# A change to a kernel

A Trainium2 kernel in raw Bass. Each change is traced through the code before it is run; then its result is given, and at the end why.

## The inputs

From the reference program:

~~~python
D_MODEL = 1024
BATCH = 1
SEQ = 512
DEPTH = 1
DEC_BATCH = 8
DEC_SEQ = 8
PAST_LEN = 4096
PAGE_SIZE = 128
CHUNK = 128
A_GROUPS = 4
A_WIDTH = 1024
A_GDIM = A_WIDTH // A_GROUPS
DN_HEADS = 8
DN_KDIM = 128
DN_VDIM = 128
DN_QK = DN_HEADS * DN_KDIM
DN_V = DN_HEADS * DN_VDIM
DN_CONV_CH = 2 * DN_QK + DN_V
CONV_W = 4
DN_CHUNK = 64
N_GROUPS = 4
EXP_PER_GROUP = 8
N_EXPERTS = N_GROUPS * EXP_PER_GROUP
TOP_K = 2
D_EXPERT = 256
N_MOD = 6
EPS = 1e-6
IN_SIZES = (A_WIDTH, A_WIDTH, DN_CONV_CH, DN_V, DN_HEADS, DN_HEADS, D_MODEL, D_MODEL)
IN_WIDTH = A_WIDTH * 2 + DN_CONV_CH + DN_V + DN_HEADS * 2 + D_MODEL * 2
kernel_name = 'hybrid_gmlp_gdn_hmoe_step'
~~~

The reference program's inputs, by name, type and shape:

~~~text
x_prompt: float32 [1, 512, 1024]
x_sample: float32 [8, 8, 1024]
c_prompt: float32 [1, 1024]
c_sample: float32 [8, 1024]
state_conv: float32 [1, 8, 3, 3072]
state_delta: float32 [1, 8, 8, 128, 128]
w_ada: float32 [1, 1024, 6144]
b_ada: float32 [1, 6144]
norm1: float32 [1, 1024]
norm2: float32 [1, 1024]
w_in: float32 [1, 1024, 8208]
conv_w: float32 [1, 4, 3072]
a_log: float32 [1, 8]
dt_bias: float32 [1, 8]
dn_norm: float32 [1, 128]
ln_v_w: float32 [1, 1024]
ln_v_b: float32 [1, 1024]
w_s: float32 [1, 4, 128, 128]
b_s: float32 [1, 4, 128]
w_pa: float32 [1, 1024, 1024]
w_pb: float32 [1, 1024, 1024]
w_o: float32 [1, 1024, 1024]
w_rg: float32 [1, 1024, 4]
b_rg: float32 [1, 4]
w_re: float32 [1, 1024, 32]
b_re: float32 [1, 32]
w_e_gate: float32 [1, 4, 8, 1024, 256]
w_e_up: float32 [1, 4, 8, 1024, 256]
w_e_down: float32 [1, 4, 8, 256, 1024]
final_norm: float32 [1024]
~~~

## The kernel

This version passes the check below. Parts that the changes do not touch are left out, as marked.

~~~python
import math
import numpy as np
import concourse.bass as bass
from concourse import mybir
from contextlib import ExitStack, contextmanager
F32 = mybir.dt.float32
BF16 = mybir.dt.bfloat16
I32 = mybir.dt.int32
U32 = mybir.dt.uint32
U16 = mybir.dt.uint16
ALU = mybir.AluOpType
ACT = mybir.ActivationFunctionType
AX = mybir.AxisListType
D = 1024
KC = D // 128
SEQ = 512
NB, NS = 8, 8
TOK = SEQ + NB * NS
HALF = TOK // 2
NT = 5
# ... lines 21 to 23 left out
NG, NE, KTOP, DE = 4, 32, 2, 256
# ... lines 25 to 29 left out
def tile_cols(t):
    return slice(128 * t, 128 * t + ROWS[t])
def load_ada_half(sp, w_ada, i, h, to, arrived):
    for b in range(2):
        col = D * b + 512 * h
# ... lines 35 to 42 left out
        def add(name, w, col, width=GW):
# ... lines 44 to 57 left out
    def load(self, sp, n, free=None):
# ... lines 59 to 99 left out
def build_constants(nc, m, step):
    g = nc.gpsimd
    def keep(ap, pattern, base, mult, op=ALU.is_ge, fill=0.0):
        step(g.affine_select(out=ap, in_=ap, compare_op=op, fill=fill, base=base, pattern=pattern,
                             channel_multiplier=mult))
    for kind, (n, b) in enumerate(((128, 128), (64, NS))):
# ... lines 106 to 116 left out
def phase_front(nc, m, ins, outs, st, psum):
    with ExitStack() as ctx:
# ... lines 119 to 121 left out
        c9 = sb("c9", [9, D])
# ... lines 123 to 131 left out
        xt = sb("xt", [128, NT, D])
        T = nc.alloc_sbuf_tensor_at("zu_T", [128, 4, 4, HALF], F32, offset=xt_at)
        sq = sb("x_sq", [128, D])
        ss = sb("x_ss", [128, NT])
        rs = sb("x_rs", [128, NT])
        vn = sb("vn", [128, NT, D])
        lnw, lnb = sb("lnw", [128, D]), sb("lnb", [128, D])
# ... lines 139 to 149 left out
        S = nc.alloc_sbuf_tensor_at("zu_S", [128, 2, 4, 128], F32, offset=srow_at)
# ... lines 151 to 160 left out
        bst, mvd, rsd, vsc, vnd = sem("v_stats"), sem("mv_done"), sem("v_rstd_done"), sem("v_scaled"), sem("vn_done")
# ... lines 162 to 175 left out
        with nc.Block() as block:
# ... lines 177 to 204 left out
            def _(pool):
# ... lines 206 to 213 left out
                g.memset(ss[:, :], 1.0).then_inc(init, 1)
# ... lines 215 to 217 left out
                for t in range(NT):
                    pool.wait_ge(xsq, t + 1)
                    q = rs[:, t:t + 1]
                    g.tensor_scalar(q, ss[:, t:t + 1], 1.0 / D, EPS, ALU.mult, ALU.add).then_inc(xstep, 1)
# ... lines 222 to 225 left out
                g.tensor_scalar(rstd[:, :], mv[:, :, 1], EPS, None, ALU.add).then_inc(rsd, 1)
                pool.wait_ge(rsd, 1)
                g.tensor_tensor(rstd[:, :], rstd[:, :], m.half[:, 0:NT], ALU.pow).then_inc(rsd, 1)
# ... lines 229 to 237 left out
            def _(act):
# ... lines 239 to 241 left out
                for t in range(4):
                    act.dma_start(xt[:, t, :], ins["x_prompt"][0, tile_cols(t), :]).then_inc(xloaded[t], 16)
# ... lines 244 to 250 left out
                for t in range(NT):
# ... lines 252 to 254 left out
                    a.activation(sq[0:ROWS[t], :], xt[0:ROWS[t], t, :], ACT.Square, accum_out=ss[0:ROWS[t], t:t + 1]).then_inc(xsq, 1)
                    if t == 0:
                        act.wait_ge(init, 2)
                        for q in range(4):
                            act.dma_start(bada[32 * q:32 * q + 9, 0:4].rearrange("p (h k) c -> p h (k c)", h=2),
                                          ins["b_ada"][0, D * (q // 2):D * (q // 2) + D].rearrange("(h x n) -> x h n", h=2, x=2)[q % 2].partition_broadcast(9)).then_inc(bloaded, 16)
# ... lines 261 to 271 left out
                for i, (j, t) in enumerate(ZV_ORDER):
# ... lines 273 to 297 left out
            def _(pe):
# ... lines 299 to 349 left out
                def zv_half(t, h):
                    if t == 2 and h == 0:
                        pe.wait_ge(xev, 5)
                    for c in range(4 * h, 4 * h + 4):
                        if t == 0:
                            pe.wait_ge(hod if c % 2 else hev, c // 2 + 1)
                        last = te.matmul(psum[:, zv_bank(t), :], m.hT[:, c, tile_cols(t)], zv0[:, c, :], start=c == 0, stop=c == KC - 1)
# ... lines 357 to 368 left out
                for i, (j, t) in enumerate(ZV_ORDER):
# ... lines 370 to 373 left out
                    elif i == 5:
# ... lines 375 to 377 left out
                        for c in range(KC):
                            for k, w in enumerate((zv0, zv1)):
                                last = te.matmul(psum[zv_rows(k, 4), k, :], m.hT[:, c, tile_cols(4)], w[:, c, :],
                                                 start=c == 0, stop=c == KC - 1, tile_position=(0, 64 * k))
                        last.then_inc(vmm, 2)
                    else:
                        pe.wait_ge(vev, i - 1)
                        for c in range(KC):
                            last = te.matmul(psum[:, zv_bank(i), :], m.hT[:, c, tile_cols(t)], zv1[:, c, :], start=c == 0, stop=c == KC - 1)
# ... lines 387 to 440 left out
                for c in range(KC):
# ... lines 442 to 444 left out
                    for t in range(4):
                        te.matmul(psum[:, c % 2, tile_cols(t)], vn[:, t, cs], wmT[:, c // 2, :], start=True, stop=True)
                    te.matmul(psum[:, 6 + c % 2, 0:64], vn[0:64, 4, cs], wmTn[:, c // 2, :], start=True, stop=True).then_inc(smm, 1)
            @block.vector
            def _(dve):
# ... lines 450 to 460 left out
                def keep_x(t):
                    dve.wait_ge(xtr, t + 1)
                    b = 2 + 2 * (t % 2)
                    v.tensor_copy(m.hT[:, :, tile_cols(t)].rearrange("p (a c) t -> p a c t", a=2),
# ... lines 465 to 580 left out
                dve.wait_ge(rsd, 2)
# ... lines 582 to 625 left out
def phase_mid(nc, m, ins, outs, st, psum):
    with ExitStack() as ctx:
# ... lines 628 to 660 left out
        S = at("S", [128, H, 128], 0, start=ring1)
# ... lines 662 to 712 left out
        qT = lambda t, hh: qkvT[:, hh, tile_cols(t)]
        kT = lambda t, hh: qkvT[:, H + hh, tile_cols(t)]
        vT = lambda t, hh: qkvT[:, 2 * H + hh, tile_cols(t)]
# ... lines 716 to 720 left out
        on_of = lambda t, g: qkvT[0:ROWS[t], hs(g), tile_cols(t)] if t < NEW else qkvT[0:64, hs(g), 0:128]
# ... lines 722 to 752 left out
        with nc.Block() as block:
# ... lines 754 to 818 left out
            def _(pool):
                p = nc.gpsimd
                p.memset(wba[:, :, :], 0.0).then_inc(init, 1)
                p.memset(m.ss[:, :, :], 1.0).then_inc(init, 1)
# ... lines 823 to 839 left out
                def gates():
                    pool.wait_ge(qsq, 8)
                    pool.wait_ge(aprep, 8)
                    sk = m.ss[:, :, H:2 * H]
# ... lines 844 to 852 left out
                def scales():
                    pool.wait_ge(qsq, 16)
                    step(p.tensor_scalar(rr[:, :, H:2 * H], m.ss[:, :, 0:H], EPS, None, ALU.add))
# ... lines 856 to 907 left out
            def _(act):
# ... lines 909 to 922 left out
                def square(n):
# ... lines 924 to 926 left out
                    for t in range(4):
                        cs = slice(128 * t, 128 * t + 128)
                        a.activation(sqb[:, cs], psum[:, 4, cs], ACT.Square, accum_out=m.ss[:, t, CH[n]:CH[n] + 1])
                    a.activation(sqn[:, :], psum[0:64, 5, 0:128], ACT.Square, accum_out=m.ss[0:64, 4, CH[n]:CH[n] + 1]).then_inc(qsq, 1)
# ... lines 931 to 1113 left out
            def _(pe):
                te = nc.tensor
                def qk_transposes(n):
# ... lines 1117 to 1119 left out
                    for t in range(NT):
                        last = te.transpose(psum[0:ROWS[t], 4 + t // 4, 128 * (t % 4):128 * (t % 4) + 128], qkvT[:, CH[n], tile_cols(t)], m.ident[:, :])
# ... lines 1122 to 1135 left out
                def between(n):
# ... lines 1137 to 1144 left out
                    if n == 2:
                        pe.wait_ge(baev, 1)
                        pe.wait_ge(init, 10)
                        for t in range(NT):
                            last = te.matmul(psum[0:ROWS[t], 6, 16 * t:16 * t + 16], baT[:, tile_cols(t)], sel[:, :], start=True, stop=True)
# ... lines 1150 to 1389 left out
                for g in G2:
                    pe.wait_ge(sd[g], 4)
                    for h in range(4):
# ... lines 1393 to 1396 left out
                        for b in range(4):
                            for part, x in enumerate((kxp(hh), qxp(hh))):
# ... lines 1399 to 1436 left out
            def _(dve):
# ... lines 1438 to 1611 left out
                def gate(t):
                    rows = ROWS[t]
                    for g in G2:
                        dve.wait_ge(otr[g], t + 1)
                        z = zzT[:, hs(g), tile_cols(t)]
# ... lines 1617 to 1689 left out
LONE = NE // 2
LONE_AT = 8
FIXED = NE // 2 + 1
STEPS = (NE + OVER_BLOCKS) // 2
LAST = FIXED - 1
GU_BUFS, WD_BUFS = 3, 4
BIG = 1e30
ROUTE_CONST = 64
ORDER = (0, 4, 1, 2, 3)
POS = {t: p for p, t in enumerate(ORDER)}
PROWS = [ROWS[t] for t in ORDER]
# ... lines 1701 to 1708 left out
class Region:
    def __init__(self, nc, offset):
        self.nc, self.offset = nc, offset
    def __call__(self, name, shape, dt=F32):
        x = self.nc.alloc_sbuf_tensor_at(name, shape, dt, offset=self.offset)
        size = 2 if dt == BF16 else 4
        for n in shape[1:]:
            size *= n
        self.offset += -(-size // 32) * 32
        return x
def expert_memory(nc, m):
    ring = m.ring_base
    weights = lambda name, offset: nc.alloc_sbuf_tensor_at(name, [128, 2, 2, KC, DE], F32, offset=offset)
    rows = lambda name, offset: nc.alloc_sbuf_tensor_at(name, [128, 2, 2, D], F32, offset=offset)
    m.spare = (ring + 49152, ring + 83968)
    base = m.merge_base = m.q_base
    m.gu = [weights("w_gate_up0", ring + 51200), weights("w_gate_up1", ring + 16384),
# ... lines 1726 to 1729 left out
    tail = Region(nc, base + 96448)
    m.iota, m.rc, m.rcb = tail("iota", [128, 128]), tail("route_const", [128, ROUTE_CONST]), tail("route_const_bf", [128, 312], BF16)
    m.slots = tail("slot_numbers", [128, 128])
    assert tail.offset <= base + 99520
    m.x2 = Region(nc, base + 99520)("x2", [128, NT, D])
class Routing:
    def __init__(self, nc, m, sem):
        small = Region(nc, m.spare[0] + 1152)
        self.gmax, self.gsum, self.gx = small("gmax", [128, NT]), small("gsum", [128, NT]), small("gx", [128, NT, NG])
        self.gone, self.pen, self.mx = small("gone", [128, NT, NG]), small("pen", [128, NT, NG]), small("mx", [128, NT])
        self.mv, self.both = small("mv", [128, 2, NT]), small("both", [128, NT, NE], BF16)
        self.v = small("slot_value", [128, 2, NT])
        assert small.offset <= m.spare[0] + 2048
        self.em = Region(nc, m.spare[1] + 4096)("em", [128, NT, NE])
        keep = Region(nc, m.merge_base + 49152)
        self.ones, self.const = keep("ones_row", [128, 128]), keep("logit_const", [128, 36])
        self.one = keep("one", [128, 2, NT, NE])
        assert keep.offset <= m.merge_base + 51200
        work = Region(nc, m.merge_base + 51200)
        self.prod = work("prod", [128, 2, NT, NE])
        self.onehot_slot = work("onehot_slot", [128, 2, NT, 128], BF16)
        self.parts = work("pair_parts", [128, 2, 2, NT, NE // 2], BF16)
        assert work.offset <= m.merge_base + 59392
        work = Region(nc, m.merge_base + 59392)
        self.onehot_step, self.count = work("onehot_step", [128, 2, NT, NE // 2], BF16), work("count_u", [128, NE], U32)
        self.step, self.chosen, self.counted, self.hot, self.tabled = (sem(n) for n in (
            "r_dve", "r_chosen", "r_counted", "r_onehot", "r_tabled"))
        self.split = sem("r_parts")
        self.table_done, self.weight_logits = sem("table_done"), sem("r_weight_logits")
        self.n = 0
        self.strict, self.onesb, self.odd = m.rcb[:, 0:128], m.rcb[:, 128:256], m.rcb[:, 276:308]
        self.low = m.rcb[:, 256:266].rearrange("p (k t) -> p k t", k=2)
        self.high = m.rcb[:, 266:276].rearrange("p (k t) -> p k t", k=2)
def choose_experts(nc, dve, m, r, lo, hi, part):
    v = nc.vector
    n = hi - lo
    at = slice(lo, hi)
    def step(i):
        r.n += 1
        i.then_inc(r.step, 1)
        dve.wait_ge(r.step, r.n)
    bc = lambda x, k: x.unsqueeze(2).broadcast_to([128, n, k])
    tt = lambda out, a, b, op: step(v.tensor_tensor(out, a, b, op))
    glog, elog = m.logits[:, at, 0:NG], m.logits[:, at, NG:36].rearrange("p t (g e) -> p t g e", g=NG)
    gmax, gone, pen, mx, em = r.gmax[:, at], r.gone[:, at, :], r.pen[:, at, :], r.mx[:, at], r.em[:, at, :]
    def first_of(out, k):
        tt(out, out, m.rc[:, 0:k].unsqueeze(1).broadcast_to([128, n, k]), ALU.mult)
# ... lines 1777 to 1788 left out
    tt(one, em, bc(mv, NE), ALU.is_equal)
    first_of(one, NE)
    if part == 1:
        v.tensor_tensor(r.both[:, at, :], r.one[:, 0, at, :], one, ALU.add).then_inc(r.chosen, 1)
def split_pairs(nc, dve, m, r, lo, hi):
    v = nc.vector
    at, shape = slice(lo, hi), [128, 2, hi - lo, NE // 2]
    one = r.one[:, :, at, :].rearrange("p k t (s u) -> p k t s u", u=2)
    for k in range(2):
        last = v.tensor_tensor(r.onehot_step[:, k, at, :], one[:, k, :, :, 0], one[:, k, :, :, 1], ALU.add)
    last.then_inc(r.split, 1)
    dve.wait_ge(r.split, 1 if lo == 0 else 2)
    for x, part in enumerate((r.high, r.low)):
        for k in range(2):
            last = v.tensor_tensor(r.parts[:, x, k, at, :], r.onehot_step[:, k, at, :],
                                   part[:, k, at].unsqueeze(2).broadcast_to([128, hi - lo, NE // 2]), ALU.mult)
def slot_rows_of(nc, dve, m, r, lo, hi, counts):
# ... lines 1806 to 1812 left out
    for k in range(2):
        i = v.tensor_tensor(r.prod[:, k, at, :], r.one[:, k, at, :], counts.rearrange("p (t e) -> p t e", e=NE), ALU.mult)
# ... lines 1815 to 1824 left out
def merge_programs(nc, m, ins, st, psum, sem):
    sb = lambda offset, name, shape, dt=F32: Region(nc, m.merge_base + offset)(name, shape, dt)
# ... lines 1827 to 1831 left out
    ss, rstd = sb(96256, "x2_ss", [128, NT + 1]), sb(96288, "x2_rstd", [128, NT])
    wr = Region(nc, m.spare[0])("w_router", [128, KC, 36])
    S = sb(51200, "S_weights", [128, 2, 3, 4, 128])
    Th = sb(63488, "T_h", [128, 3, 4, HALF])
    wo1 = sb(63488, "w_o_second", [128, KC, GW])
    modp = sb(79872, "mod_prompt", [128, 3, D])
    n2 = sb(92160, "norm2b", [128, D])
    junk = sb(18432, "x2_sq_out", [128, D], BF16)
    xs = sb(20480, "x2_step", [128, 2, GW])
    h2 = sb(24576, "h2", [128, 2, D])
    modn = sb(51200, "mod_new", [128, 3, D])
    h2T = Region(nc, m.spare[1])("h2T", [128, KC, 128])
# ... lines 1844 to 1847 left out
    omm, oev, x2d, sc2 = sem("o_mm"), sem("o_ev"), sem("x2_done"), sem("sc2_done")
    xsq, rsd, hsc, h2d, h2tr, h2ev, h2st = (sem(n) for n in ("x2_sq", "x2_rs", "h2_scaled", "h2_done", "h2_tr", "h2T_done", "h2_stored0"))
    h2st = [h2st, sem("h2_stored1")]
    lmm, ld, o1ld, rconst = sem("logit_mm"), sem("logit_done"), sem("w_o_second_loaded"), sem("route_consts")
    x2st = sem("x2_stored")
    m.merged = dict(h2d=h2d, h2tr=h2tr, h2st=h2st, ld=ld, x2st=x2st)
    xwd, x4tr, shd, cmm, cd = sem("last_tile_scaled"), sem("last_tile_tr"), sem("shift_row"), sem("const_mm"), sem("const_done")
    r = m.routing = Routing(nc, m, sem)
    END = NT - 1
    first = st.at["ga0"]
    mod = lambda p: modn if ORDER[p] == 4 else modp
    PAIRS = 14
    tile_of = lambda i: i // 2 + 1
    gate = lambda i: tile_of(i) % 2 == 0
    gev_after = lambda i: 4 + 2 * sum(gate(k) for k in range(i + 1))
    mev_after = lambda i: sum((0 if gate(k) else 2 if tile_of(k) < 4 else 4) for k in range(i + 1))
    mixer = lambda q: m.aT if q < 4 else m.zzT
    half = token_half
    n0, n1 = (lambda j: slice(128 * j, 128 * j + 128)), (lambda j: slice(256 + 128 * j, 384 + 128 * j))
    def sync(sp):
        st.load(sp, first + 2, (gev, 4))
        for q in range(1, 7):
            st.load(sp, first + 2 + q, (prod, 14 * q))
            if q == 6:
                sp.dma_start(wo1[:, :, :], ins["w_o"][0][:, GW:].rearrange("(c p) n -> p c n", p=128)).then_inc(o1ld, 16)
        sp.wait_ge(prod, 7 * PAIRS)
        load_gate_up(sp, m, ins, 0, (0, 1))
        sp.wait_ge(win, 7 * PAIRS)
# ... lines 1876 to 1887 stand in the diff
        load_down(sp, m, ins, 2, (4, 5))
        sp.wait_ge(h2d, NT)
        sp.wait_ge(h2tr, END)
# ... lines 1891 to 1897 stand in the diff
        p.memset(m.logits[:, :, :], 0.0).then_inc(init, 1)
        n = [0]
        def step(i):
            n[0] += 1
            i.then_inc(rconst, 1)
            pool.wait_ge(rconst, n[0])
        route_constants(nc, m, step)
        pool.wait_ge(prod, 84)
        pool.dma_start(wr[:, :, 0:NG], ins["w_rg"][0].rearrange("(c p) n -> p c n", p=128)).then_inc(rld, 16)
        pool.dma_start(wr[:, :, NG:36], ins["w_re"][0].rearrange("(c p) n -> p c n", p=128)).then_inc(rld, 16)
        pool.dma_start(m.rbias[:, 0:NG], ins["b_rg"][0].partition_broadcast(128)).then_inc(rld, 16)
        pool.dma_start(m.rbias[:, NG:36], ins["b_re"][0].partition_broadcast(128)).then_inc(rld, 16)
        pool.wait_ge(prod, 7 * PAIRS)
        p.memset(r.ones[:, :], 1.0).then_inc(init, 1)
        for t in range(NT):
            pool.wait_ge(xsq, t + 1)
            q = rstd[:, t:t + 1]
            p.tensor_scalar(q, ss[:, t:t + 1], 1.0 / D, EPS, ALU.mult, ALU.add).then_inc(rsd, 1)
# ... lines 1916 to 1925 stand in the diff
        for t in range(4):
            act.dma_start(m.x2[:, t, :], ins["x_prompt"][0, tile_cols(t), :]).then_inc(xld, 16)
        act.dma_start(m.x2[0:64, 4, :], ins["x_sample"].rearrange("b s d -> (b s) d")).then_inc(xld, 16)
        act.wait_ge(m.delta0_late, 32)
        act.dma_start(modp[:, :, :], m.mod_dram[0, 2 * D:5 * D].partition_broadcast(128)).then_inc(mld, 16)
        act.dma_start(n2[:, :], ins["norm2"][0].partition_broadcast(128)).then_inc(mld, 16)
        w0 = st.ring[:, first % 2]
        for n in range(4):
            a.activation(sg[:, n, :].rearrange("p (a t) -> p a t", a=6), w0[:, 0:6, 128 * n:128 * n + 96], ACT.Sigmoid).then_inc(gev, 1)
        for i in range(PAIRS):
            j, u = i % 2, tmp[:, i % 2]
            act.wait_ge(prod, 7 * i + 1)
            if i >= 2:
                act.wait_ge(win, 7 * (i - 1))
                act.wait_ge(gev, gev_after(i - 2))
                act.wait_ge(mev, mev_after(i - 2))
            a.copy(u[:, 0, :], psum[:, 7 * i % 8, 0:HALF]).then_inc(p1d, 1)
            if not gate(i):
                continue
            act.wait_ge(mev, mev_after(i))
# ... lines 1946 to 1950 left out
        for b in range(NB):
            act.dma_start(modn[NS * b:NS * b + NS], m.mod_dram[1 + b, 2 * D:5 * D].partition_broadcast(NS)).then_inc(nld, 16)
            act.dma_start(modn[64 + NS * b:64 + NS * b + NS, 0, :], m.mod_dram[1 + b, 2 * D:3 * D].partition_broadcast(NS)).then_inc(nld, 16)
# ... lines 1954 to 1958 left out
        def square(p):
# ... lines 1960 to 1963 left out
            a.activation(junk[0:rows, :], m.x2[0:rows, ORDER[p], :], ACT.Square, accum_out=ss[0:rows, p:p + 1]).then_inc(xsq, 1)
        def square_half(j):
            cols = slice(GW * j, GW * j + GW)
            act.wait_ge(x2d, 2 * END + j + 1)
            act.wait_ge(xsq, END + j)
            a.activation(junk[:, cols], m.x2[:, ORDER[END], cols], ACT.Square, accum_out=ss[:, END + j:END + j + 1]).then_inc(xsq, 1)
        def store_h2(p):
            act.wait_ge(h2d, p + 1)
            act.dma_start(m.h2_dram[tile_cols(ORDER[p]), :], h2[0:PROWS[p], p % 2, :]).then_inc(h2st[p % 2], 16)
        def keep_h2T(p):
            rows = PROWS[p] + (PROWS[p] == 64)
            act.wait_ge(h2tr, p + 1)
            if p:
                act.wait_ge(lmm, p)
            a.copy(h2T[:, :, 0:rows].rearrange("p (a c) t -> p a c t", a=2),
                   psum[:, 4:6, :].rearrange("p a (c t) -> p a c t", t=128)[:, :, :, 0:rows]).then_inc(h2ev, 1)
        def keep_half(j):
            act.wait_ge(x4tr, j + 1)
            act.wait_ge(lmm, END)
            a.copy(h2T[:, 4 * j:4 * j + 4, :].rearrange("p c t -> p (c t)"), psum[:, 4 + j, :]).then_inc(h2ev, 1)
        square(0)
        for p in range(1, END):
            store_h2(p - 1)
            keep_h2T(p - 1)
            square(p)
        store_h2(END - 1)
        keep_h2T(END - 1)
# ... lines 1991 to 1996 stand in the diff
        te = nc.tensor
        def product(i, k, w, x):
            n = 7 * i + k
            if n >= 8 and (n - 8) % 7 == 0:
                pe.wait_ge(p1d, (n - 8) // 7 + 1)
            elif n >= 8:
                pe.wait_ge(win, 7 * ((n - 8) // 7) + (0, 2, 1, 5, 4, 6, 7)[(n - 8) % 7])
            for c in range(4):
                last = te.matmul(psum[:, n % 8, 0:HALF], w[:, c, :], x[:, c, :], start=c == 0, stop=c == 3)
            last.then_inc(prod, 1)
        for i in range(PAIRS):
            q, j = tile_of(i), i % 2
            if j == 0:
                w = st.wait(pe, first + q)
            X = m.hT if gate(i) else mixer(q)
            T = Th if gate(i) else Taz
            product(i, 0, w[:, 0:4, n0(j)], half(X, 0, 0))
            product(i, 1, w[:, 4:8, n0(j)], half(X, 1, 0))
            pe.wait_ge(sd, 4 * i + 4)
# ... lines 2016 to 2028 left out
        def o_half(p, j, cs):
            tile, i = ORDER[p], 2 * p + j
            if i >= 4 and cs[0] == 0:
                pe.wait_ge(oev, i - 3)
            for c in cs:
                last = te.matmul(psum[:, i % 4, :], mT[:, c, tile_cols(tile)], wo[j][:, c, :], start=c == 0, stop=c == KC - 1)
            if cs[-1] == KC - 1:
                last.then_inc(omm, 1)
        def o_new(p):
            for c in range(KC):
                for j in range(2):
                    last = te.matmul(psum[64 * j:64 * j + 64, (2 * p + j) % 4, :], mT[:, c, tile_cols(4)], wo[j][:, c, :],
                                     start=c == 0, stop=c == KC - 1, tile_position=(0, 64 * j))
            last.then_inc(omm, 2)
# ... lines 2043 to 2053 left out
        def last_transposes(j):
            pe.wait_ge(xwd, j + 1)
            pe.wait_ge(h2ev, END)
            for c in range(4):
                last = te.transpose(psum[:, 4 + j, 128 * c:128 * c + 128], h2[:, END % 2, GW * j + 128 * c:GW * j + 128 * c + 128], m.ident[:, :])
# ... lines 2059 to 2072 left out
        three = lambda x: x.unsqueeze(1).broadcast_to([x.shape[0], 3, NE])
        two = lambda x: x.unsqueeze(1).broadcast_to([x.shape[0], 2, NE])
        cut = lambda x: x.rearrange("p (t e) -> p t e", e=NE)
        both = r.both
        def early_counts():
            pe.wait_ge(r.chosen, 1)
            pe.wait_ge(oev, 8)
            te.matmul(cut(psum[:, 2, 0:96]), r.onesb, three(r.odd), start=True, stop=False)
            te.matmul(psum[:, 2, 0:32], r.strict, both[:, 0, :], start=False, stop=False)
            te.matmul(psum[:, 2, 32:64], r.strict[0:64, :], both[0:64, 1, :], start=False, stop=False)
            te.matmul(psum[:, 2, 64:96], r.strict, both[:, 2, :], start=False, stop=False)
            te.matmul(cut(psum[:, 2, 32:96]), r.onesb, two(both[:, 0, :]), start=False, stop=False)
            te.matmul(psum[:, 2, 64:96], r.onesb[0:64, :], both[0:64, 1, :], start=False, stop=True).then_inc(r.counted, 1)
            te.matmul(cut(psum[:, 3, 0:96]), r.onesb, three(both[:, 0, :]), start=True, stop=False)
            te.matmul(cut(psum[:, 3, 0:96]), r.onesb[0:64, :], three(both[0:64, 1, :]), start=False, stop=False)
            te.matmul(cut(psum[:, 3, 0:96]), r.onesb, three(both[:, 2, :]), start=False, stop=False)
            te.matmul(cut(psum[:, 3, 0:64]), r.onesb, two(r.odd), start=False, stop=False)
# ... lines 2090 to 2095 left out
        def table(lo, hi):
            pe.wait_ge(r.hot, 1 if lo == 0 else 2)
            for p in range(lo, hi):
                rows = PROWS[p]
                for k in range(2):
                    for x in range(2):
                        last = te.matmul(psum[:, 2, 128:144], r.onehot_slot[0:rows, k, p, :], r.parts[0:rows, x, k, p, :],
                                         start=p == k == x == 0, stop=p == END and k == x == 1)
            if hi == NT:
                last.then_inc(r.tabled, 1)
        whole = range(KC)
        o_half(0, 0, whole)
        o_half(0, 1, whole)
        o_new(1)
        h2_transposes(0)
        o_half(2, 0, range(0, 2))
        logits(0)
        o_half(2, 0, range(2, KC))
        for p in range(2, NT):
            if p > 2:
                o_half(p, 0, whole)
            h2_transposes(p - 1)
            if p == 3:
# ... lines 2119 to 2126 stand in the diff
        last_transposes(1)
        logits(END, range(4, KC))
        late_counts()
        table(EARLY_POS, NT)
    def vector(dve):
        v = nc.vector
        t3 = lambda x: x.rearrange("p (a t) -> p a t", a=2)
        def sums(i):
            j, o = i % 2, S[:, i % 2]
            w = st.wait(dve, first + tile_of(i))
            if i >= 2:
                dve.wait_ge(prod, 7 * (i - 1))
            w11, w12, w21, w22 = w[:, 0:4, n0(j)], w[:, 4:8, n0(j)], w[:, 0:4, n1(j)], w[:, 4:8, n1(j)]
            v.tensor_tensor(o[:, 0], w21, w22, ALU.add).then_inc(sd, 1)
            dve.wait_ge(sd, 4 * i + 1)
            v.tensor_tensor(o[:, 1], o[:, 0], w11, ALU.subtract).then_inc(sd, 1)
            v.tensor_tensor(w21, w11, w21, ALU.subtract).then_inc(sd, 1)
            dve.wait_ge(sd, 4 * i + 2)
            v.tensor_tensor(o[:, 2], w12, o[:, 1], ALU.subtract).then_inc(sd, 1)
        sums(0)
# ... lines 2147 to 2210 left out
        def residual(p, j):
            i, tile, rows = 2 * p + j, ORDER[p], PROWS[p]
            dve.wait_ge(omm, i + 1)
# ... lines 2214 to 2216 left out
            x = m.x2[0:rows, tile, GW * j:GW * j + GW]
            v.tensor_tensor(x, x, xs[0:rows, j, :], ALU.add).then_inc(x2d, 1)
        def second_norm(p):
            rows = PROWS[p]
            dve.wait_ge(rsd, 2 * p + 2)
# ... lines 2222 to 2225 left out
            v.scalar_tensor_tensor(h, m.x2[0:rows, ORDER[p], :], rstd[0:rows, p:p + 1], mod(p)[0:rows, 2, :], ALU.mult, ALU.mult).then_inc(hsc, 1)
            dve.wait_ge(hsc, p + 1)
            v.tensor_tensor(h, h, mod(p)[0:rows, 1, :], ALU.add).then_inc(h2d, 1)
        def scaled(j):
            cols = slice(GW * j, GW * j + GW)
            if j == 0:
                dve.wait_ge(h2tr, END - 1)
                dve.wait_ge(h2st[END % 2], 16 * (END // 2))
            dve.wait_ge(x2d, 2 * END + j + 1)
            v.tensor_tensor(h2[:, END % 2, cols], m.x2[:, ORDER[END], cols], modp[:, 2, cols], ALU.mult).then_inc(xwd, 1)
# ... lines 2236 to 2243 left out
        add_logits(0)
        second_norm(1)
        residual(2, 0)
        add_logits(1)
        residual(2, 1)
        second_norm(2)
        residual(3, 0)
        dve.wait_ge(cmm, 1)
        v.tensor_copy(r.const[:, :], psum[:, 7, 64:100]).then_inc(cd, 1)
        add_logits(2)
        residual(3, 1)
        dve.wait_ge(ld, 3)
        choose_experts(nc, dve, m, r, 0, EARLY_POS, 0)
        second_norm(3)
        choose_experts(nc, dve, m, r, 0, EARLY_POS, 1)
        residual(END, 0)
        scaled(0)
        split_pairs(nc, dve, m, r, 0, EARLY_POS)
        add_logits(3)
# ... lines 2263 to 2269 stand in the diff
        dve.wait_ge(lmm, NT)
        dve.wait_ge(cd, 1)
        v.scalar_tensor_tensor(m.logits[:, END, :], psum[:, 6 + END % 2, 0:36], rstd[:, END:], r.const[:, :], ALU.mult, ALU.add).then_inc(ld, 1)
        dve.wait_ge(ld, NT)
        choose_experts(nc, dve, m, r, EARLY_POS, NT, 0)
        choose_experts(nc, dve, m, r, EARLY_POS, NT, 1)
        split_pairs(nc, dve, m, r, EARLY_POS, NT)
        slot_rows_of(nc, dve, m, r, EARLY_POS, NT, psum[:, 3, 0:64])
        v.tensor_tensor(m.w[:, :, 1], r.mv[:, 1, :], r.mv[:, 0, :], ALU.subtract).then_inc(r.weight_logits, 1)
        v.tensor_tensor(r.gx[:, :, :], m.logits[:, :, 0:NG], r.gmax[:, :].unsqueeze(2).broadcast_to([128, NT, NG]), ALU.subtract).then_inc(r.weight_logits, 1)
        v.tensor_scalar(r.count[:, :], psum[:, 3, 64:96], -1.0, 0.0, ALU.add, ALU.max)
        dve.wait_ge(r.tabled, 1)
        v.tensor_scalar(m.pairs[:, 0:NE // 2], psum[:, 2, 128:144], -1.0, EMPTY, ALU.mult, ALU.add).then_inc(r.table_done, 1)
        dve.wait_ge(r.table_done, 1)
        v.tensor_scalar(m.toks[:, 0:NE // 2], m.pairs[:, 0:NE // 2], 1, None, ALU.logical_shift_right).then_inc(r.table_done, 1)
    return dict(sync=sync, gpsimd=gpsimd, scalar=scalar, tensor=tensor, vector=vector)
def route_constants(nc, m, step):
    p = nc.gpsimd
    ints = m.ints
# ... lines 2289 to 2300 left out
    for q in range(2):
        step(p.memset(high[:, :, q], 256.0 * (8 - ORDER[q])))
# ... lines 2303 to 2307 left out
def expert_programs(nc, m, ins, psum, sem):
    sb = Region(nc, m.merge_base + 49152)
    ac = sb("act", [128, 2, DE])
    sb = Region(nc, m.merge_base + 51200)
    xg = sb("x_gathered", [128, 2, D])
    xT, aT = sb("xT", [128, 2, KC, 128]), sb("actT", [128, 2, 2, 128])
    m.y_last = Region(nc, m.spare[1])("y_last", [128, D])
    wide = Region(nc, sb.offset)
    slot_rows, ovc = wide("slot_rows", [128, 2 * NT, 128]), wide("ovc", [128, OVER_BLOCKS, NE])
    yo = sb("y_block", [128, 2, D])
    assert wide.offset <= sb.offset
    sg = Region(nc, m.spare[0])("silu_gate", [128, 2, DE])
    r = m.routing
    OVER_STEPS = STEPS - NE // 2
    pr = sb("prod_all", [128, 2 * NT, NE])
# ... lines 2323 to 2325 left out
    nov = sb("nov", [128, NE])
    z, incl = sb("z", [128, NE + 1]), sb("incl", [128, NE])
# ... lines 2328 to 2334 left out
    overd, constd = sem("over_done"), sem("route_constants_used")
    onesr = m.rc[:, 32:64]
    gu, wd = m.gu, m.wd
    m.fin_ss = sb("fin_ss", [128, NT])
    m.rows_of, wl = sb("rows_of", [128, TOK]), sb("weight_last", [128, 2, NT])
    assert sb.offset <= m.merge_base + 87232
    zeroed, lwd, lmd, lkd = sem("last_rows_zeroed"), sem("slot_rows_done"), sem("rows_of_mm"), sem("rows_of_kept")
    even = lambda s: s // 2 + 1 - int(s >= LAST)
    gth, sct = ([sem(f"{n}{i}") for i in range(2)] for n in ("gathered", "scattered"))
    xtr, xev, gmm, sgd, acd, atr, aev, dmm, yev = (sem(n) for n in (
        "moe_xtr", "moe_xev", "moe_gu", "moe_silu", "moe_act", "moe_atr", "moe_aev", "moe_down", "moe_yev"))
    m.yev = yev
    side = lambda u: slice(CAP * u, CAP * u + CAP)
    def all_steps(eng, run, after=lambda hi: None):
        run(0, FIXED)
        eng.wait_ge(overd, 1)
        n = eng.value_load(m.over[0:1, OVER_BLOCKS:OVER_BLOCKS + 1], min_val=0, max_val=OVER_BLOCKS)
        with eng.If(n > 0):
            run(FIXED, STEPS)
            after(STEPS)
            eng.nop()
        with eng.Else():
# ... lines 2357 to 2365 stand in the diff
                return 2 * pair, 2 * pair + 1
            at = 2 * (pair - NE // 2)
            sp.wait_ge(overd, 1)
            return tuple(sp.value_load(m.over[0:1, at + u:at + u + 1], min_val=0, max_val=NE - 1) for u in range(1 if pair == LONE else 2))
        def run(lo, hi):
            for s in range(lo - WD_BUFS if lo else 0, hi):
                g, d = s + GU_BUFS, s + WD_BUFS
# ... lines 2373 to 2378 stand in the diff
            sp.wait_ge(gmm, hi if lo else hi - 2)
        all_steps(sp, run)
    def gpsimd(pool):
        p = nc.gpsimd
        pool.wait_ge(h2st[0], 48)
        pool.wait_ge(h2st[1], 32)
        last_tok, last_pair = p.to_reg(TOK - 1), p.to_reg(2 * TOK - 1)
        def gather(s):
            if s >= 2:
                pool.wait_ge(xtr, s - 1)
            p.indirect_dma_start(out=xg[:, s % 2, :], out_offset=None, in_=m.h2_dram[:, :],
                                 in_offset=bass.IndirectOffsetOnAxis(ap=m.toks[:, block_pair(s):block_pair(s) + 1], axis=0),
                                 bounds_check=last_tok, oob_is_err=False).then_inc(gth[s % 2], 16)
        def scatter(s):
            pool.wait_ge(yev, s + 1)
            p.indirect_dma_start(out=m.y_dram[:, :], out_offset=bass.IndirectOffsetOnAxis(ap=m.pairs[:, block_pair(s):block_pair(s) + 1], axis=0),
                                 in_=yo[:, s % 2, :], in_offset=None,
                                 bounds_check=last_pair, oob_is_err=False).then_inc(sct[s % 2], 16)
        def run(lo, hi):
            pool.wait_ge(r.table_done, 2)
# ... lines 2399 to 2443 left out
    def tensor(pe):
        te = nc.tensor
        def x_transposes(s):
            pe.wait_ge(gth[s % 2], 16 * (s // 2 + 1))
# ... lines 2448 to 2452 left out
        def gate_up(s):
            pe.wait_ge(*((m.gu_first_half, 64) if s == LAST else (m.gu_loaded[s % GU_BUFS], 64 * (s // GU_BUFS + 1))))
# ... lines 2455 to 2457 left out
            for c in range(KC):
                if s == LAST and c == KC // 2:
                    pe.wait_ge(m.gu_loaded[s % GU_BUFS], 64 * (s // GU_BUFS + 1))
                for u in range(1 if s == LONE_AT else 2):
                    last = te.matmul(psum[side(u), s % 2, :], xT[:, s % 2, c, side(u)], gu[s % GU_BUFS][:, u, :, c, :],
# ... lines 2463 to 2508 left out
    def vector(dve):
# ... lines 2510 to 2518 left out
        def weights():
# ... lines 2520 to 2525 left out
            tt(wl[:, :, :], r.onehot_step[:, :, :, block_pair(LAST)], m.w[:, :, :].rearrange("p t k -> p k t"), ALU.mult)
# ... lines 2527 to 2530 left out
        def over_blocks():
            step(v.tensor_scalar(r.count[:, :], r.count[:, :], 6, None, ALU.logical_shift_right))
            step(v.tensor_scalar(nov[:, :], r.count[:, :], -1.0, None, ALU.add))
            step(v.memset(z[:, 0:1], 0.0))
            step(v.tensor_tensor_scan(z[:, 1:NE + 1], onesr, nov[:, :], 0.0, ALU.mult, ALU.add))
            tt(incl[:, :], z[:, 1:NE + 1], m.iota[:, 0:32], ALU.add)
            step(v.tensor_scalar(incl[:, :], incl[:, :], 1.0, None, ALU.add))
            step(v.tensor_scalar(ovi[:, :], m.iota[:, 0:OVER_BLOCKS], -1.0, 0.0, ALU.add, ALU.max))
        def over_counts():
            full = [128, OVER_BLOCKS, NE]
            tt(ovc[:, :, :], incl[:, :].unsqueeze(1).broadcast_to(full), ovi[:, :].unsqueeze(2).broadcast_to(full), ALU.is_le)
            step(v.tensor_reduce(ovf[:, 0:OVER_BLOCKS], ovc[:, :, :], AX.X, ALU.add))
            step(v.tensor_scalar(ovf[:, 0:OVER_BLOCKS], ovf[:, 0:OVER_BLOCKS], float(NE - 1), None, ALU.min))
            step(v.tensor_scalar(ovf[:, OVER_BLOCKS:], incl[:, NE - 1:NE], -1.0, 0.0, ALU.add, ALU.max))
            v.tensor_copy(m.over[:, :], ovf[:, :]).then_inc(overd, 1)
        def over_pairs():
            tt(pr[:, :, :], one2, m.iota[:, 0:32].unsqueeze(1).broadcast_to([128, 2 * NT, NE]), ALU.mult)
# ... lines 2548 to 2550 left out
            tt(pr[:, :, :], one2, z[:, 0:NE].unsqueeze(1).broadcast_to([128, 2 * NT, NE]), ALU.mult)
            step(v.tensor_reduce(z_[:, :], pr[:, :, :], AX.X, ALU.add))
        def over_slots():
# ... lines 2554 to 2558 left out
            step(v.scalar_tensor_tensor(t_[:, :], t_[:, :], float(NE - 1), ind[:, :], ALU.add, ALU.mult))
            tt(blk[:, :], t_[:, :], e_[:, :], ALU.add)
            step(v.scalar_tensor_tensor(blk[:, :], blk[:, :], NE + 0.5, blk[:, :], ALU.is_gt, ALU.add))
            step(v.tensor_scalar(step_[:, :], blk[:, :], 0.5, -0.25, ALU.mult, ALU.add))
            step(v.tensor_scalar(step_[:, :], step_[:, :], ROUND, ROUND, ALU.add, ALU.subtract))
            step(v.scalar_tensor_tensor(side_[:, :], step_[:, :], -2.0, blk[:, :], ALU.mult, ALU.add))
            step(v.scalar_tensor_tensor(slot[:, :], side_[:, :], float(CAP), s0[:, :], ALU.mult, ALU.add))
            step(v.tensor_tensor(obs[:, :, :], m.iota[:, NE // 2:STEPS].unsqueeze(1).broadcast_to(pairs),
                                 step_[:, :].unsqueeze(2).broadcast_to(pairs), ALU.is_equal))
            for x in range(2):
                v.tensor_tensor(obl[:, x], obs[:, :, :], m.rcb[:, 266 - 10 * x:276 - 10 * x].unsqueeze(2).broadcast_to(pairs), ALU.mult)
            for i in range(2 * NT):
                last = v.tensor_scalar(osl[:, i, :], m.iota[:, :], slot[:, i:i + 1], None, ALU.is_equal)
            last.then_inc(over_hot, 1)
            dve.wait_ge(over_hot, 1)
            v.nop().then_inc(constd, 1)
        def over_table_columns():
            dve.wait_ge(over_tabled, 1)
            v.tensor_scalar(m.pairs[:, NE // 2:STEPS], psum[:, 7, 256:256 + OVER_STEPS], -1.0, EMPTY, ALU.mult, ALU.add).then_inc(over_table, 1)
            dve.wait_ge(over_table, 1)
            v.tensor_scalar(m.toks[:, NE // 2:STEPS], m.pairs[:, NE // 2:STEPS], 1, None, ALU.logical_shift_right).then_inc(over_table, 1)
        def x_evacuate(s):
            dve.wait_ge(xtr, s + 1)
            if s >= 2:
                dve.wait_ge(gmm, s - 1)
# ... lines 2584 to 2593 stand in the diff
                if s == 1:
                    over_slots()
                dve.wait_ge(sgd, s + 1)
                if s == 1:
                    over_table_columns()
                if s >= 2:
                    dve.wait_ge(atr, s - 1)
                v.tensor_tensor(ac[:, s % 2, :], sg[:, s % 2, :], psum[:, s % 2, DE:2 * DE], ALU.mult).then_inc(acd, 1)
                dve.wait_ge(atr, s + 1)
                if s >= 2:
                    dve.wait_ge(dmm, s - 1)
                v.tensor_copy(aT[:, s % 2].rearrange("p c s -> p (c s)"), psum[:, 6 + s % 2, 0:256]).then_inc(aev, 1)
                if s + 1 < hi:
                    x_evacuate(s + 1)
        all_steps(dve, run)
    return dict(sync=sync, gpsimd=gpsimd, scalar=scalar, tensor=tensor, vector=vector)
def load_gate_up(sp, m, ins, s, experts):
    if s == LAST:
        for h in range(2):
            cs = slice(KC // 2 * h, KC // 2 * (h + 1))
            for u, e in enumerate(experts):
                for k, name in enumerate(("w_e_gate", "w_e_up")):
                    w = ins[name][0].rearrange("g e (p c) f -> (g e) p c f", p=128)
                    sp.dma_start(m.gu[s % GU_BUFS][:, u, k, cs], w[e][:, cs]).then_inc(m.gu_loaded[s % GU_BUFS] if h else m.gu_first_half, 16)
        return
    parts = 2 // len(experts)
    for u, e in enumerate(experts):
        for k, name in enumerate(("w_e_gate", "w_e_up")):
            w = ins[name][0].rearrange("g e (p c) f -> (g e) p c f", p=128)
# ... lines 2623 to 2628 stand in the diff
def load_down(sp, m, ins, s, experts):
    parts = 2 // len(experts)
    for u, e in enumerate(experts):
        w = ins["w_e_down"][0].rearrange("g e (p c) d -> (g e) p c d", p=128)
        for h in range(parts):
            cs = slice(2 // parts * h, 2 // parts * (h + 1))
            sp.dma_start(m.wd[s % WD_BUFS][:, u, cs], w[e][:, cs]).then_inc(m.wd_loaded[s % WD_BUFS], 16)
def final_programs(nc, m, ins, outs, psum, sem):
    sb = Region(nc, m.kept_rows)
    x2 = sb("x2_again", [128, NT, D])
    gp, gn, fn = sb("g2_prompt", [128, D]), sb("g2_new", [64, D]), sb("final_norm_b", [128, D])
    y = [Region(nc, m.gu_base + 8192 * t if t < 4 else m.y_base)(f"y_pairs{t}", [128, 2, D]) for t in range(NT)]
    sb = Region(nc, m.merge_base + 103616)
    diag = sb("diag_weight", [128, NT, 2, 128])
    yg = sb("y_gated", [128, 2, D])
    sb = Region(nc, m.merge_base + 87232)
    sq, y_last_g = sb("fin_sq", [128, D]), sb("y_last_gated", [128, D])
    EARLY = 2
    ss, rs = m.fin_ss, sb("fin_rs", [128, NT])
    gpld, g2ld, x2ld, x2late = sem("g2_prompt_loaded"), sem("g2_loaded"), sem("x2_reloaded"), [sem(f"x2_reloaded{t}") for t in range(EARLY, NT)]
# ... lines 2649 to 2652 left out
    x = lambda t: x2[0:ROWS[t], t, :]
    out = lambda t: y[t][0:ROWS[t], 0, :]
    banks = lambda t: slice(2 * (0, 1, 3, 2, 0)[t], 2 * (0, 1, 3, 2, 0)[t] + 2)
    def sync(sp):
        def load_x(t, to):
            sp.dma_start(x2[0:ROWS[t], t, :], m.x2_dram[tile_cols(t), :]).then_inc(to, 16)
# ... lines 2659 to 2661 left out
        sp.dma_start(gp[:, :], m.mod_dram[0, 5 * D:].partition_broadcast(128)).then_inc(gpld, 16)
        for t in range(EARLY):
            load_x(t, x2ld)
        for b in range(NB):
            sp.dma_start(gn[NS * b:NS * b + NS], m.mod_dram[1 + b, 5 * D:].partition_broadcast(NS)).then_inc(g2ld, 16)
# ... lines 2667 to 2675 left out
        for t in range(NT):
            sp.wait_ge(fo, t + 1)
            dst = outs["y_prompt"][0, tile_cols(t), :] if t < 4 else outs["y_sample"].rearrange("b s d -> (b s) d")
            sp.dma_start(dst, out(t)).then_inc(m.y_stored, 16)
        sp.wait_ge(m.y_stored, 16 * NT)
    def gpsimd(pool):
        p = nc.gpsimd
        for t in range(NT):
            q = rs[:, t:t + 1]
            pool.wait_ge(fq, t + 1)
            p.tensor_scalar(q, ss[:, t:t + 1], 1.0 / D, EPS, ALU.mult, ALU.add).then_inc(fr, 1)
            pool.wait_ge(fr, 2 * t + 1)
            p.tensor_tensor(q, q, m.half[:, 0:1], ALU.pow).then_inc(fr, 1)
    def scalar(act):
# ... lines 2690 to 2694 left out
        for t in range(NT):
# ... lines 2696 to 2698 left out
            a.activation(sq[0:ROWS[t], :], x(t), ACT.Square, accum_out=ss[0:ROWS[t], t:t + 1]).then_inc(fq, 1)
    def tensor(pe):
        te = nc.tensor
        pe.wait_ge(dg, 1)
        for t in range(NT):
            r = ROWS[t]
            if t < EARLY:
                pe.wait_ge(lg, 1)
                for hf in range(2):
                    last = te.matmul(psum[:, banks(t).start + hf, :], m.rows_of[:, tile_cols(t)], y_last_g[:, 512 * hf:512 * hf + 512],
# ... lines 2709 to 2719 left out
            for hf in range(2):
                last = te.matmul(acc[:, hf, :], m.rows_of[:, tile_cols(t)], m.y_last[:, 512 * hf:512 * hf + 512], start=False, stop=True)
# ... lines 2722 to 2788 left out
def program(nc, ins, outs):
    ctx = ExitStack()
    with ctx:
        m = Mem()
        sb = lambda name, shape, dt=F32: ctx.enter_context(nc.sbuf_tensor(name, shape, dt))
        m.mod_dram = nc.dram_tensor("mod_scratch", (9, 6 * D), F32, kind="Internal").ap()
        m.h2_dram, m.x2_dram = (nc.dram_tensor(n, (TOK, D), F32, kind="Internal").ap() for n in ("h2_scratch", "x2_scratch"))
# ... lines 2796 to 2798 left out
        m.y_dram = nc.dram_tensor("pair_scratch", (2 * TOK, D), F32, kind="Internal").ap()
# ... lines 2800 to 2808 left out
        m.pairs, m.toks = sb("pairs", [128, STEPS], U32), sb("toks", [128, STEPS], U32)
        with ExitStack() as mixers:
# ... lines 2811 to 2821 left out
            m.ss = msb("ss_qk", [128, NT, 16])
# ... lines 2823 to 2826 left out
            m.gu_loaded = [kept(f"gu_loaded{i}") for i in range(GU_BUFS)]
# ... lines 2828 to 2831 left out
_OUTS = [("y_prompt", (1, SEQ, D)), ("y_sample", (NB, NS, D)), ("conv_prompt", (1, 1, HIST, 3 * D)),
         ("conv_sample", (1, NB, HIST, 3 * D)), ("delta_prompt", (1, 1, H, 128, 128)),
         ("delta_sample", (1, NB, H, 128, 128)), ("chunk_v_sample", (1, NB, NS, D))]
# ... lines 2835 to 2839 left out
    ins = {name: nc.dram_tensor(name, a.shape, mybir.dt.from_np(a.dtype), kind="ExternalInput").ap()
           for name, a in arrays.items()}
# ... lines 2842 to 2845 left out
~~~

## The check

Each version is built for the chip and then run in the instruction-level simulator with its race detector on. The run must end, and the outputs must be finite and agree with the reference within bounds. A version can fail by a data race, a semaphore race, a deadlock, NaN or inf, wrong values, a read of memory that it has not written, or a refusal by the build. The simulator fills memory that was never written with NaN and refuses most reads of bytes that still belong to an earlier tile.

## Change 1, to the kernel above

~~~diff
--- before.py
+++ after.py
@@ -1876,12 +1876,12 @@
         sp.wait_ge(mev, mev_after(PAIRS - 1))
         load_down(sp, m, ins, 0, (0, 1))
         load_gate_up(sp, m, ins, 1, (2, 3))
-        for p, t in enumerate(ORDER):
+        for p, t in enumerate(ORDER[:END]):
             sp.wait_ge(x2d, 2 * p + 2)
             sp.dma_start(m.x2_dram[tile_cols(t), :], m.x2[0:ROWS[t], t, :]).then_inc(x2st, 16)
-            if p == NT - 2:
-                sp.wait_ge(omm, 10)
-                load_down(sp, m, ins, 1, (2, 3))
+        sp.wait_ge(omm, 10)
+        load_down(sp, m, ins, 1, (2, 3))
+        load_gate_up_of(sp, m, ins, 2, 0, 4)
         sp.wait_ge(xwd, 2)
         sp.wait_ge(xsq, NT + 1)
         sp.wait_ge(x2st, 16 * NT)
@@ -1891,7 +1891,6 @@
         sp.wait_ge(x4tr, 2)
         sp.wait_ge(h2st[0], 48)
         sp.wait_ge(h2st[1], 32)
-        load_gate_up(sp, m, ins, 2, (4, 5))
     def gpsimd(pool):
         p = nc.gpsimd
         p.memset(ss[:, :], 1.0).then_inc(init, 1)
@@ -1916,10 +1915,8 @@
             pool.wait_ge(rsd, 2 * t + 1)
             if t == END:
                 pool.wait_ge(xsq, NT + 1)
-                p.tensor_scalar(ss[:, NT:NT + 1], ss[:, NT:NT + 1], 1.0 / D, None, ALU.mult).then_inc(rsd, 1)
+                p.tensor_scalar(q, ss[:, NT:NT + 1], 1.0 / D, q, ALU.mult, ALU.add).then_inc(rsd, 1)
                 pool.wait_ge(rsd, 2 * t + 2)
-                p.tensor_tensor(q, q, ss[:, NT:NT + 1], ALU.add).then_inc(rsd, 1)
-                pool.wait_ge(rsd, 2 * t + 3)
             p.tensor_tensor(q, q, m.half[:, 0:1], ALU.pow).then_inc(rsd, 1)
     def scalar(act):
         a = nc.scalar
@@ -1991,6 +1988,7 @@
         square_half(0)
         keep_half(0)
         square_half(1)
+        act.dma_start(m.x2_dram[tile_cols(ORDER[END]), :], m.x2[:, ORDER[END], :]).then_inc(x2st, 16)
         keep_half(1)
         store_h2(END)
     def tensor(pe):
@@ -2119,8 +2117,9 @@
                 constant_logits()
             o_half(p, 1, range(0, 4))
             logits(p - 1)
+            if p == END:
+                early_counts()
             o_half(p, 1, range(4, KC))
-        early_counts()
         last_transposes(0)
         logits(END, range(0, 4))
         table(0, EARLY_POS)
@@ -2263,7 +2262,7 @@
         slot_rows_of(nc, dve, m, r, 0, EARLY_POS, psum[:, 2, 0:96])
         residual(END, 1)
         scaled(1)
-        dve.wait_ge(rsd, 2 * END + 4)
+        dve.wait_ge(rsd, 2 * END + 3)
         dve.wait_ge(x4tr, 2)
         h = h2[:, END % 2, :]
         v.scalar_tensor_tensor(h, h, rstd[:, END:], modp[:, 1, :], ALU.mult, ALU.add).then_inc(h2d, 1)
@@ -2357,9 +2356,9 @@
             after(FIXED)
             eng.nop()
     def sync(sp):
+        sp.wait_ge(gth[0], 16)
+        load_gate_up_of(sp, m, ins, 2, 1, 5)
         load_down_of(sp, m, ins, 3, 0, 6)
-        sp.wait_ge(constd, 1)
-        load_down_of(sp, m, ins, 3, 1, 7)
         def experts(s):
             pair = block_pair(s)
             if pair < NE // 2:
@@ -2373,6 +2372,9 @@
                 if max(lo, GU_BUFS) <= g < hi:
                     sp.wait_ge(gmm, s + 1)
                     load_gate_up(sp, m, ins, g, experts(g))
+                if s == 1:
+                    sp.wait_ge(constd, 1)
+                    load_down_of(sp, m, ins, 3, 1, 7)
                 if max(lo, WD_BUFS) <= d < hi:
                     sp.wait_ge(dmm, s + 1)
                     load_down(sp, m, ins, d, experts(d))
@@ -2584,10 +2586,10 @@
             v.tensor_copy(xT[:, s % 2].rearrange("p (a c) s -> p a (c s)", a=2), psum[:, 2:4, :]).then_inc(xev, 1)
         def run(lo, hi):
             if lo == 0:
-                over_blocks()
                 weights()
             x_evacuate(lo)
             if lo == 0:
+                over_blocks()
                 over_counts()
                 over_pairs()
             for s in range(lo, hi):
@@ -2623,6 +2625,10 @@
             for h in range(parts):
                 cs = slice(KC // parts * h, KC // parts * (h + 1))
                 sp.dma_start(m.gu[s % GU_BUFS][:, u, k, cs], w[e][:, cs]).then_inc(m.gu_loaded[s % GU_BUFS], 16)
+def load_gate_up_of(sp, m, ins, s, u, e):
+    for k, name in enumerate(("w_e_gate", "w_e_up")):
+        w = ins[name][0].rearrange("g e (p c) f -> (g e) p c f", p=128)
+        sp.dma_start(m.gu[s % GU_BUFS][:, u, k], w[e]).then_inc(m.gu_loaded[s % GU_BUFS], 16)
 def load_down_of(sp, m, ins, s, u, e):
     w = ins["w_e_down"][0].rearrange("g e (p c) d -> (g e) p c d", p=128)
     sp.dma_start(m.wd[s % WD_BUFS][:, u], w[e]).then_inc(m.wd_loaded[s % WD_BUFS], 16)
~~~

### Trace

1. The diff, hunk by hunk.
 - Merge `sync`: stores of `m.x2` only for `ORDER[:END]`. `load_down` 1 and a new `load_gate_up_of(…, 2, 0, 4)` follow `omm` 10.
 - The end of merge `sync` loses `load_gate_up(…, 2, (4, 5))`.
 - Merge `gpsimd`: at t = 4 two instructions on `ss`, `q` become one, so `rsd` ends one lower.
 - Merge `scalar`: the x2 store of `ORDER[END]` goes to the ACT queue, on `x2st`.
 - Merge `tensor`: `early_counts()` (banks 2, 3) moves inside `p == END`, between the halves of `o_half(4, 1, …)`.
 - Merge `vector`: the `rsd` wait becomes `2 * END + 3`.
 - Expert `sync`: wait `gth[0]` 16, gate/up 2 side 1, down 3 side 0. Down 3 side 1 moves to `s == 1` behind `constd`.
 - Expert `vector`: `over_blocks()` moves from before `weights()` to after `x_evacuate(0)`.
 - New helper `load_gate_up_of`.

2. `rsd`. Tiles 0 to 3 give 8. At t = 4 the first `tensor_scalar` gives 9 and `pool.wait_ge(rsd, 9)` holds. `xsq` 6 is awaited, since four squares and two halves make 6. The new instruction computes `ss[NT]/D + q` and gives 10, wait 10, and `pow` gives 11. The vector wait is 2*4+3 = 11, which matches. The operand `q` is a [128, 1] fp32 pointer scalar beside an immediate; the Trainium skill's pages on the Vector engine's scalar operands describe such mixes, though for that engine. On Pool the skill does not say. Each partition reads its own value and the wait on 9 has made it visible.

3. `x2st`. SP stores four tiles (64) and ACT one (16), and `sp.wait_ge(x2st, 16 * NT)` asks for 80, the full total. Does the ACT store see the finished tile? `square_half(1)` has `act.wait_ge(x2d, 2 * END + j + 1)` = 10, the second half of residual 4. The tile has 128 rows (`ORDER[4]` is 3), so the unsliced source matches its destination. Closed by that wait.

4. Gate/up 2. The side-0 helper makes two DMAs of 16, the side-1 helper two more: 64, as `gate_up(2)` awaits on `gu_loaded[2]`. The address of `m.gu[2]` is in lines left out. The side-0 load now runs with only `omm` 10 before it, so all output matmuls are complete, but what else lives there cannot be read. That stays open without being a finding.

5. `early_counts()` at p = 4. Does PE wait for something that needs its own later work? It needs `r.chosen` 1 and `oev` 8. Vector reaches `chosen` after residual(3, 1) (`omm` 8), `ld` 3 and second_norm(3) (`rsd` 8). None of that needs `omm` 10 or `last_transposes`. `oev` 8 covers i = 7, the last user of bank 3; i = 6 was the last of bank 2. The open group `o_half(4, 1)` is i = 9, bank 1, so `start=True` in banks 2 and 3 clears none of its bits. No cycle and no shared zero region.

6. Expert `sync`. `gth[0]` 16 comes from gather(0), which waits for `h2st` and `table_done` 2. Vector and ACT supply these without the new SP loads. A third gather waits `xtr` 1, so the count cannot be confused in between. `constd` comes from `over_slots()` at vector's s = 1. SP at s = 0 waits `gmm` 1 and `dmm` 1, at s = 1 `gmm` 2; these use buffers 0 and 1 already issued. Down 3 side 1 is issued before d = 7 at s = 3, so `wd_loaded[3]` gets 32 first. In the overflow run s starts at 13 and never equals 1, so there is no second load.

7. `over_blocks()`. It begins with `step(v.tensor_scalar(r.count[:, :], r.count[:, :], 6, None, ALU.logical_shift_right))`. Where is `r.count`? `work = Region(nc, m.merge_base + 59392)` holds first `onehot_step`, [128, 2, 5, 16] BF16 = 320 bytes, then `count_u`, 32 words. So count is at merge_base + 59712 to 59840.

8. Where is `xT`? `sb = Region(nc, m.merge_base + 51200)` gives `xg` 2*1024*4 = 8192 bytes, ending at 59392. `xT` [128, 2, 8, 128] F32 takes 59392 to 67584, and slot 0 is 59392 to 63488. Count therefore lies in bytes 320 to 448 of slot 0: chunk c = 0, columns 80 to 111.

9. Order before the change: `over_blocks()` and `weights()` consumed count and `onehot_step`, then `x_evacuate(0)` covered them. Now `x_evacuate(0)` runs first: `v.tensor_copy(xT[:, s % 2]…, psum[:, 2:4, :]).then_inc(xev, 1)` writes all 4096 bytes of slot 0, count included. `weights()` still stands before it, so `onehot_step` survives that far.

10. Two accesses then conflict. First, the shift reads and writes bytes the copy has just written, and no `dve.wait_ge(xev, …)` lies between them; the Trainium skill's VectorE page says the DRAIN does not make a same-engine read-after-write safe.
 Second, the shift writes those bytes in place while PE, released by `xev`, runs the first gate/up matmul. That reads `xT[:, 0, 0, side(u)]`; across u = 0 and 1 the sides cover the columns used, 80 to 111 among them. Could anything order the shift before PE? `xev` is incremented by the earlier copy, and the shift increments only the step semaphore. Could anything order it after PE? Vector's waits on `gmm` start at `s >= 2`. Nothing orders them.

11. The values fail as well: count becomes token float bits shifted by 6, so `nov`, `z` and `m.over` are nonsense, and columns 80 to 111 of chunk 0 may be corrupted for expert 1. That shows later than the conflicting access.

12. Weighing: the counters, the PE reorder and the split loads hold on the printed lines; gate/up 2's unseen address is a lesser unknown. The moved `over_blocks()` touches live `xT` bytes with no order on any schedule. The race detector is expected to report it at the start of the expert phase, before wrong block counts reach an output. The forecast is a data race.

Verdict before the run: it fails with a data race (chance of passing: 4 in 100).

### Result

The version failed with a data race.

~~~text
RaceCondition: Single-core race (core 0)
READ(count_u_5589) without proper synchronization with prior op WRITE(xT_5592) which is DVE instruction #1037, but this READ is only synchronized with DVE instructions through #1026.
Prior Instruction I-9544 : DVE TensorCopy wait:S[moe_xtr]>=1 out=[dt.float32@xT_5592_set:[[2048, 128], [1, 1024]]] in=[dt.float32@ps_set+1024:[[4096, 128], [1, 1024]]]  update:S[moe_xev]++1
Current Instruction I-9545 : DVE TensorScalarPtr out=[dt.uint32@count_u_5589_set:[[32, 128], [1, 32]]] in=[dt.uint32@count_u_5589_set:[[32, 128], [1, 32]], 6] op0=AluOpType.logical_shift_right reverse0=False op1=AluOpType.bypass reverse1=False apply_transpose=False is_tensor_scalar_addr=False is_scalar_tensor_tensor=False is_tensor_tensor_scan=False negate_second_output=False  update:S[r_dve]++1
~~~

## Trying a fix

Steps 7 to 10 found it: the prior op is `x_evacuate(0)`, DVE #1037, writing all 1024 words of `xT` slot 0; the current op is the shift by 6 on the 32 words of `count_u`, synchronised only through #1026. Shift and `nov` must precede that copy; no later step reads `r.count`.

~~~diff
--- before.py
+++ after.py
@@ -2531,7 +2531,8 @@
                 last = v.tensor_scalar(slot_rows[:, i, :], m.slots[:, :], value[:, i:i + 1], wl[:, k, p:p + 1], ALU.is_equal, ALU.mult)
             last.then_inc(lwd, 1)
-        def over_blocks():
+        def count_blocks():
             step(v.tensor_scalar(r.count[:, :], r.count[:, :], 6, None, ALU.logical_shift_right))
             step(v.tensor_scalar(nov[:, :], r.count[:, :], -1.0, None, ALU.add))
+        def over_blocks():
             step(v.memset(z[:, 0:1], 0.0))
             step(v.tensor_tensor_scan(z[:, 1:NE + 1], onesr, nov[:, :], 0.0, ALU.mult, ALU.add))
@@ -2587,4 +2588,5 @@
         def run(lo, hi):
             if lo == 0:
+                count_blocks()
                 weights()
             x_evacuate(lo)
~~~

Both accesses to `r.count` finish, each with its step wait, before `xT` slot 0 is written. `nov` has its own bytes past `y_block`, so the scan can stay after `x_evacuate(0)`, as the change wants. The operations and step counts stay the same. The remaining risk is a second fault hidden so far: the split load of gate/up 2 at an unprinted address, or down 3 side 1 behind `constd`. Both look likely to hold. Chance of passing: 85 in 100.

The patched version passed the check.

The run confirms that shift and `nov` ahead of the copy end the race, and no second fault showed; the patched version was not run on a chip. It cures the fault and gives up part of the move: two of the seven operations stand before `x_evacuate(0)` again. "Shift and `nov` must precede that copy" is too strong, since `work("count_u", [128, NE], U32)` could be placed on bytes outside `xT`. That no later step reads `r.count` holds for the printed lines. That both accesses finish before the copy starts rests on the waits of the step helper in the expert phase, whose lines are left out.

## Why change 1 failed

Bytes that two buffers share may be overwritten only after the last use of the earlier buffer. Before the change the program order of `run(0, FIXED)`, with `over_blocks()` first and its step waits, gave that.

A chip would be harmed too (not run). The Trainium skill's VectorE page denies that the DRAIN protects a same-engine read-after-write, and even in perfect order the counts would already be gone.

The trace in hindsight. The forecast was right. Steps 7 to 9 decided it, and all three recount correctly. Step 10's first conflict is the reported pair. Its second one, the shift's write against the PE read, rests partly on left-out lines of `gate_up` and of the step helper; the message does not name it, and the patched version lacks it because the shift is finished before `xev` is incremented. Step 11's wrong counts are likewise absent there. Step 4 says that only `omm` 10 stands before the side-0 load, which is too narrow: SP has by then also waited for `prod`, `win`, `mev` and `x2d` 8. Step 4 also left the address of `m.gu[2]` open, and step 2 rested Pool's pointer operand on pages for another engine; the patched version keeps both changes and passed, which settles them for the simulator and build only.

To carry over. When a call is moved past a write, compute the byte ranges of everything the call reads and writes, including buffers placed by fixed offset under other names. Check that the write does not cover a value that the call still needs, and that the call does not overwrite a value of that write that is still needed.
